# A change to a kernel

A Trainium2 kernel in Tile. Each change is traced through the code before it is run; then its result is given, and at the end why.

## The inputs

From the reference program:

~~~python
D_MODEL = 1024
BATCH = 1
SEQ = 256
DEPTH = 1
CONV_CH = 512
CONV_KERNEL = 31
ATTN_HEADS = 4
ATTN_HEAD_DIM = 64
ATTN_V_DIM = 2 * ATTN_HEAD_DIM
ATTN_WIDTH = ATTN_HEADS * ATTN_V_DIM
MIX_WIDTH = CONV_CH + ATTN_WIDTH
IN_COLS = 2 * CONV_CH + 3 * ATTN_WIDTH
N_EXPERTS = 32
TOP_K = 4
D_FF = D_MODEL
SWIGLU_LIMIT = 7.0
SWIGLU_ALPHA = 1.702
Q_BLOCK = 128
ROW_BLOCK = 256
N_MOD = 6
EPS = 1e-5
kernel_name = "hymba_conformer_diffattn_moe_adaln"
_drawn_inputs = setup_inputs
def setup_inputs(seed: int = 0) -> dict:
    key = jax.random.key(seed)
    ks = jax.random.split(key, 24)
    L, D, E = DEPTH, D_MODEL, N_EXPERTS
    n = lambda k, shape, s: jax.random.normal(k, shape, jnp.float32) * s
    return {
        "x": n(ks[0], (BATCH, SEQ, D), 1.0),
        "c": n(ks[1], (BATCH, D), 1.0),
        "w_ada": n(ks[2], (L, D, N_MOD * D), 0.5 * D ** -0.5),
        "b_ada": n(ks[3], (L, N_MOD * D), 0.02),
        "norm1_g": 1.0 + n(ks[4], (L, D), 0.02),
        "w_in": n(ks[5], (L, D, IN_COLS), D ** -0.5),
        "q_norm_g": 1.0 + n(ks[6], (L, ATTN_HEAD_DIM), 0.02),
        "k_norm_g": 1.0 + n(ks[7], (L, ATTN_HEAD_DIM), 0.02),
        "lambda_q1": n(ks[8], (L, ATTN_HEAD_DIM), 0.1),
        "lambda_k1": n(ks[9], (L, ATTN_HEAD_DIM), 0.1),
        "lambda_q2": n(ks[10], (L, ATTN_HEAD_DIM), 0.1),
        "lambda_k2": n(ks[11], (L, ATTN_HEAD_DIM), 0.1),
        "subln_g": 1.0 + n(ks[12], (L, ATTN_V_DIM), 0.02),
        "conv_w": n(ks[13], (L, CONV_KERNEL, CONV_CH), CONV_KERNEL ** -0.5),
        "conv_b": n(ks[14], (L, CONV_CH), 0.02),
        "conv_ln_g": 1.0 + n(ks[15], (L, CONV_CH), 0.02),
        "conv_ln_b": n(ks[16], (L, CONV_CH), 0.02),
        "w_out": n(ks[17], (L, MIX_WIDTH, D), MIX_WIDTH ** -0.5),
        "norm2_g": 1.0 + n(ks[18], (L, D), 0.02),
        "w_router": n(ks[19], (L, D, E), D ** -0.5),
        "b_router": n(ks[20], (L, E), 0.01),
        "w_gate_up": n(ks[21], (L, E, D, 2 * D_FF), D ** -0.5),
        "b_gate_up": n(ks[22], (L, E, 2 * D_FF), 0.02),
        "w_down": n(ks[23], (L, E, D_FF, D), D_FF ** -0.5),
        "b_down": n(jax.random.fold_in(key, 99), (L, E, D), 0.02),
    }
def setup_inputs(seed=0):
    import zlib
    import numpy as np
    out = dict(_drawn_inputs(seed))
    spreads = {}
    factors = {'norm1_g': 6.111,
     'q_norm_g': 8.0,
     'k_norm_g': 8.0,
     'lambda_q1': 3.524,
     'lambda_k1': 8.0,
     'lambda_q2': 8.0,
     'subln_g': 7.83,
     'conv_b': 8.0,
     'conv_ln_g': 8.0,
     'conv_ln_b': 8.0,
     'norm2_g': 3.878,
     'b_router': 4.593,
     'b_gate_up': 8.0,
     'b_down': 8.0}
    for name, (base, spread) in spreads.items():
        noise = np.random.default_rng([zlib.crc32(name.encode()), seed]).standard_normal(out[name].shape)
        drawn = base * np.exp(spread * noise) if base else spread * noise
        out[name] = __import__('jax').numpy.asarray(drawn.astype(out[name].dtype))
    for name, factor in factors.items():
        out[name] = (out[name] * factor).astype(out[name].dtype)
    return out
~~~

## The kernel

This version passes the check below. Parts that the changes do not touch are left out, as marked.

~~~python
import concourse.bass as bass
import concourse.tile as tile
from concourse import mybir
F32 = mybir.dt.float32
BF = mybir.dt.bfloat16
I32 = mybir.dt.int32
AF = mybir.ActivationFunctionType
OP = mybir.AluOpType
AX = mybir.AxisListType
ET = mybir.EngineType
PSUM = bass.MemoryType.PSUM
T = 256
NT = 2
KD = 8
NE = 32
EPS = 1e-5
LAM0 = 0.2
SLOPES = [2.0 ** (-2 * (h + 1)) for h in range(4)]
PC = {}
_n = 0
for _name, _w in (("c", 8), ("n1", 8), ("n2", 8), ("bada", 48), ("cw", 124), ("cb", 4), ("lg", 4), ("lb", 4),
                  ("qg", 1), ("kg", 1), ("sg", 1), ("lam", 256), ("br", 32), ("wr", 256)):
    PC[_name] = (_n, _n + _w)
    _n += _w
NPAR = _n
def hybrid_layer(tc, xT_d, par_d, ada_d, win_d, wout_d, bgu_d, bdn_d, wgu_d, wdn_d, out_d):
    nc = tc.nc
    V, A, G, TE = nc.vector, nc.scalar, nc.gpsimd, nc.tensor
    opened = []
    def pool(**kw):
        p = tc.tile_pool(reuse_waits="tile", **kw)
        r = p.__enter__()
        opened.append((r, p))
        return r
    def close(r):
        i = [j for j, (a, _) in enumerate(opened) if a is r][0]
        opened.pop(i)[1].__exit__(None, None, None)
    cp = pool(name="keep", bufs=1, side="left")
    ringA = pool(name="ringA", bufs=8, side="left")
    ringW = pool(name="ringW", bufs=4, side="left")
    mid = pool(name="mid", bufs=1, side="left")
    early = pool(name="early", bufs=1, side="right")
    par = mid.tile([128, NPAR], F32, name="par")
    nc.sync.dma_start(par, par_d)
    xT = cp.tile([128, KD, T], F32, name="xT")
    for i in range(2):
        nc.sync.dma_start(xT[:, 4 * i:4 * i + 4], xT_d[:, 4 * i:4 * i + 4])
    def pc(name, i=None, j=None):
        a, b = PC[name]
        if i is None:
            return par[:, a:b]
        return par[:, a + i:a + (i + 1 if j is None else j)]
    def chunk(src, pl=ringA):
        t = pl.tile([128, 2048], F32, name="w")
        nc.sync.dma_start(t, src)
        return t
# ... lines 57 to 63 stand in the diff
    sq1 = early.tile([128, KD, T], F32, name="hT")
    qT = early.tile([128, 4, T], F32, name="qT")
    kT = early.tile([128, 4, T], F32, name="kT")
    alibi = early.tile([128, 4, NT, T], BF, name="alibi")
    bgu = early.tile([NE, 2048], F32, name="s8")
    vt = early.tile([128, NT, 512], F32, name="vt")
    b3m = early.tile([NE, 2048], BF, name="osb")
    dist = early.tile([128, NT, T], F32, name="sqq")
    for q in range(4):
# ... lines 73 to 92 stand in the diff
    G.iota(iota, pattern=[[1, T]], base=1, channel_multiplier=0, allow_small_or_imprecise_dtypes=True)
    G.iota(dist, pattern=[[-128, NT], [1, T]], base=0, channel_multiplier=-1,
           allow_small_or_imprecise_dtypes=True)
    def rms_scale(ss, n, width, tag, between=lambda: None):
        m, r, t, u = [(cp if tag == "2" and i == 1 else mid).tile([128, width], I32 if i == 2 else F32, name=x + tag)
                      for i, x in enumerate(("rm", "rr", "rsi", "rsu"))]
        V.tensor_scalar(m, ss, 1.0 / n, EPS, op0=OP.mult, op1=OP.add)
        between()
        V.tensor_scalar(t, m.bitcast(I32), -0.5, 1597463007.0, op0=OP.mult, op1=OP.add)
        y = t.bitcast(F32)
        for i in range(3):
            V.tensor_tensor(u, y, y, OP.mult)
            between()
            V.scalar_tensor_tensor(u, u, -0.5, m, op0=OP.mult, op1=OP.mult)
            between()
            V.scalar_tensor_tensor(r if i == 2 else y, u, 1.5, y, op0=OP.add, op1=OP.mult)
            between()
        return r
    order = tc.manual_schedule(engines={ET.PE, ET.DVE, ET.Activation, ET.SP, ET.Pool})
    order.__enter__()
    zero = mid.tile([128, 512], BF, name="zero")
    V.memset(zero, 0.0)
    identf = cp.tile([128, 128], F32, name="identf")
    V.tensor_scalar(identf, dgrid, 0.0, None, op0=OP.is_equal)
# ... lines 117 to 122 stand in the diff
        V.memset(quad[32 * i:32 * i + 1], 1.0)
    ps_c = pool(name="ps_c", bufs=1, space=PSUM, side="right")
    pcr = [ps_c.tile([128, 512], F32, name=f"cr{i}") for i in range(2)]
    for i in range(8):
        TE.matmul(pcr[i % 2], zero[:, 0:128], zero, start=True, stop=True)
# ... lines 128 to 133 stand in the diff
            TE.transpose(pcr[h][:, k * 128:k * 128 + 128], cs[:, 4 * h + k:4 * h + k + 1].to_broadcast([128, 128]),
                         identf)
# ... lines 136 to 141 stand in the diff
            V.scalar_tensor_tensor(w, w, 1.0, crow, op0=OP.mult, op1=OP.mult,
                                   accum_out=modT[:, s, 2 * q + i:2 * q + i + 1])
        if 1 not in halves:
            return
        m = modT[:, s, 2 * q:2 * q + 2]
        V.tensor_add(m, m, pc("bada", 8 * s + 2 * q, 8 * s + 2 * q + 2))
    for q in range(4):
        part = slice(2 * q, 2 * q + 2)
        A.activation(sq1[:, part], xT[:, part], AF.Square)
    ssr = ps_c.tile([128, T], F32, name="ss")
    for k in range(KD):
        g = k % 4 * 32
        TE.matmul(ssr[g:g + 32], mean512[:, 0:32], sq1[:, k], start=k < 4, stop=k > 3)
    ssrow = mid.tile([128, T], F32, name="ssrow")
    A.activation(ssrow, ssr, AF.Copy)
    ss1 = ps_c.tile([128, NT], F32, name="ss")
    for t in range(NT):
        TE.matmul(ss1[:, t:t + 1], ssrow[:, t * 128:t * 128 + 128], quad, start=True, stop=True)
    a1 = mid.tile([128, KD], F32, name="a1")
# ... lines 161 to 169 stand in the diff
        TE.transpose(rb[:, t * 128:t * 128 + 128], r1[:, t:t + 1].to_broadcast([128, 128]), identf)
    hT = early.tile([128, KD, T], F32, name="hT")
    def norm_x(q):
        ks = slice(2 * q, 2 * q + 2)
        V.tensor_mul(hT[:, ks], xT[:, ks], rb[:, None, :].to_broadcast([128, 2, T]))
    def make_h(q):
        for k in range(2 * q, 2 * q + 2):
            if k % 2:
                A.activation(hT[:, k], hT[:, k], AF.Identity, scale=a1[:, k:k + 1], bias=modT[:, 0, k:k + 1])
            else:
                V.tensor_scalar(hT[:, k], hT[:, k], a1[:, k:k + 1], modT[:, 0, k:k + 1],
                                op0=OP.mult, op1=OP.add)
    pcv = [ps_c.tile([128, 2, T], F32, name=f"cv{j}") for j in range(4)]
    def conv_in(q, j):
        for g in range(2):
            for kk in range(2):
                k = 2 * q + kk
                o = kk * 1024 + g * 512 + j * 128
# ... lines 188 to 216 stand in the diff
    b3 = cp.tile([96, 2048], BF, name="b3")
    identb = mid.tile([128, 128], BF, name="identb")
    before = mid.tile([128, 128], BF, name="before")
    onesb = mid.tile([128, 128], BF, name="onesb")
    ehot = cp.tile([96, NE], BF, name="ehot")
    eh = early.tile([96, 3, NE], F32, name="eh")
# ... lines 223 to 280 stand in the diff
    pall = early.tile([128, 8, T], F32, name="s8")
    osb = early.tile([128, 8, 128], F32, name="osb")
    PQ, SQ = {}, {}
    def proj(w, t):
        PQ[w, t] = ps_s.tile([128, 512], F32, name="pq", bufs=4)
        for k in range(KD):
            TE.matmul(PQ[w, t], hT[:, k, t * 128:t * 128 + 128],
                      WI[1 + w, k // 4][:, (k % 4) * 512:(k % 4) * 512 + 512], start=k == 0, stop=k == KD - 1)
    def head_squares(w, t):
        if t == 0:
            SQ[w] = mid.tile([128, NT, 8], F32, name=f"sq{w}")
        sq = early.tile([128, 512], F32, name="sqq")
        A.activation(sq, PQ[w, t], AF.Square)
        V.tensor_reduce(SQ[w][:, t], sq.rearrange("p (g i) -> p g i", i=64), axis=AX.X, op=OP.add)
    def head_norm(w):
        r = rms_scale(SQ[w].rearrange("p a b -> p (a b)"), 64, 16, f"q{w}")
        for t in range(NT):
            qn = early.tile([128, 8, 64], F32, name="qn", bufs=2)
            V.tensor_mul(qn, PQ[w, t].rearrange("p (g i) -> p g i", i=64),
                         r[:, 8 * t:8 * t + 8, None].to_broadcast([128, 8, 64]))
            PQ[w, t] = qn
    def head_turn(w, t):
        qn = PQ[w, t]
        tp = ps_s.tile([128, 4, 128], F32, name="pt", bufs=2)
        for h in range(4):
            TE.transpose(tp[:, h], qn[:, 2 * h:2 * h + 2].rearrange("p a b -> p (a b)"), identf)
        ts = slice(t * 128, t * 128 + 128)
        A.activation((qT, kT)[w][:, :, ts], tp, AF.Copy, scale=(gq8, pc("kg"))[w])
    SC, SM = {}, {}
    def scores(h):
        SC[h] = sp = [ps_s.tile([128, NT, T], F32, name="pq", bufs=4) for c in range(2)]
        for t in range(NT):
            for c in range(2):
                cs_ = slice(64 * c, 64 * c + 64)
                TE.matmul(sp[c][:, t], qT[cs_, h, t * 128:t * 128 + 128], kT[cs_, h], start=t == 0, stop=False,
                          skip_group_check=True)
        for c in range(2):
            TE.matmul(sp[c], identb, alibi[:, h], start=False, stop=True, skip_group_check=True)
    def softmax(h):
        sp = SC.pop(h)
        nm = early.tile([128, 2, NT], F32, name="nm", bufs=2)
        for c in range(2):
            V.tensor_reduce(nm[:, c], sp[c], axis=AX.X, op=OP.max, negate=True)
        p1 = early.tile([128, NT, T], F32, name="p1", bufs=2)
        sm = early.tile([128, 2, NT], F32, name="smx", bufs=2)
        for c in range(2):
            for t in range(NT):
                A.activation(p1[:, t] if c else pall[:, 2 * h + t], sp[c][:, t], AF.Exp, bias=nm[:, c, t:t + 1],
                             accum_out=sm[:, c, t:t + 1])
        SM[h] = p1, sm
    def difference(h):
        p1, sm = SM.pop(h)
        V.reciprocal(sm, sm)
        V.tensor_mul(sm[:, 1], sm[:, 1], nlam.to_broadcast([128, NT]))
        for t in range(NT):
            p0 = pall[:, 2 * h + t]
            V.tensor_scalar(p0, p0, sm[:, 0, t:t + 1], None, op0=OP.mult)
            V.scalar_tensor_tensor(p0, p1[:, t], sm[:, 1, t:t + 1], p0, op0=OP.mult, op1=OP.add)
    PO = {}
    def turn_p(h):
        for u in (2 * h, 2 * h + 1):
            pt = ps_s.tile([128, NT, 128], F32, name="pt", bufs=2)
            for kt in range(NT):
                TE.transpose(pt[:, kt], pall[:, u, kt * 128:kt * 128 + 128], identf)
            A.activation(pall[:, u], pt.rearrange("p a b -> p (a b)"), AF.Copy)
    def attend(u):
        h = u // 2
        if u % 4 == 0:
            PO[u // 4] = ps_s.tile([128, 4, 128], F32, name="po")
        po = PO[u // 4][:, u % 4]
        for kt in range(NT):
            TE.matmul(po, pall[:, u, kt * 128:kt * 128 + 128], vt[:, kt, h * 128:h * 128 + 128], start=kt == 0, stop=kt == NT - 1)
    def head_out(i, **kw):
        sq = early.tile([128, 4, 128], F32, name="sqq")
        A.activation(sq, PO[i], AF.Square)
        ss = mid.tile([128, 4], F32, name="sso", bufs=2)
        V.tensor_reduce(ss, sq, axis=AX.X, op=OP.add)
        ro = rms_scale(ss, 128, 4, f"o{i}", **kw)
        V.tensor_mul(osb[:, 4 * i:4 * i + 4], PO[i], ro[:, :, None].to_broadcast([128, 4, 128]))
    def head_mix(h):
        pt = ps_s.tile([128, NT, 128], F32, name="pt", bufs=2)
        for t in range(NT):
# ... lines 363 to 437 stand in the diff
            o = (k % 2) * 1024 + d * 128
# ... lines 439 to 488 stand in the diff
    pattern = [ringA] * 8 + [ringB] * 7 + [ringW] * 4
    counter = [0]
    def wtile():
        pl = pattern[(counter[0]) % len(pattern)]
        counter[0] += 1
        return pl.tile([128, 2048], F32, name="w")
    def wchunk(src):
        t = wtile()
        nc.sync.dma_start(t, src)
        return t
    x2 = xT
    xtok = cp.tile([128, NT, 1024], F32, name="xtok")
    ss2 = ps_s.tile([128, 2], F32, name="po")
    pl = ps_s.tile([128, NT, NE], F32, name="pc")
    S2 = {}
    s2all = late.tile([128, T], F32, name="s2all")
    ones1 = late.tile([128, 1], F32, name="ones1")
    G.memset(ones1, 1.0)
# ... lines 507 to 516 stand in the diff
            TE.matmul(pl[:, t], x2[:, d, ts], wr[:, d], start=d == 0 and t == 0, stop=d == KD - 1,
                      skip_group_check=True)
    def squares(s2, first):
        for t in range(NT):
            TE.matmul(ss2[:, t:t + 1], s2[:, t * 128:t * 128 + 128], ones1, start=first and t == 0, stop=not first,
                      skip_group_check=True)
    def turn_x(t, q):
        px = ps_s.tile([128, 4, 128], F32, name="pt", bufs=2)
# ... lines 525 to 539 stand in the diff
    squares(s2all, True)
    route(KD - 1)
    squares(S2[7], False)
    for t in range(NT):
        turn_x(t, 1)
    warm = ps_s.tile([128, 512], F32, name="pt", bufs=2)
    for i in range(8):
        TE.matmul(warm, zero[:, 0:128], zero, start=True, stop=True)
    r2 = rms_scale(ss2, 1024, NT, "2")
    L = cp.tile([128, NT, NE], F32, name="L")
    m8 = cp.tile([128, NT, 8], F32, name="m8")
    mk = cp.tile([128, NT, NE], F32, name="mk")
    eq = mid.tile([128, NT, NE], F32, name="eq")
    need = mid.tile([128, NT], F32, name="need")
    cum = mid.tile([128, NT, NE], F32, name="cum")
    ge = cp.tile([128, NT, NE], F32, name="ge")
    nmx = cp.tile([128, NT], F32, name="nmx")
    gs = cp.tile([128, NT], F32, name="gs")
    mkb = mid.tile([128, NT, NE], BF, name="mkb")
    for t in range(NT):
        V.scalar_tensor_tensor(L[:, t], pl[:, t], r2[:, t:t + 1], rbias, op0=OP.mult, op1=OP.add)
    for t in range(NT):
        V.max(m8[:, t], L[:, t])
    fourth = m8[:, :, 3:4].to_broadcast([128, NT, NE])
    V.tensor_tensor(eq, L, fourth, OP.is_equal)
    V.tensor_tensor(mk, L, fourth, OP.is_gt)
    V.tensor_reduce(need, mk, axis=AX.X, op=OP.add, negate=True)
    for t in range(NT):
        V.tensor_tensor_scan(cum[:, t], eq[:, t], eq[:, t], 0.0, op0=OP.add, op1=OP.max)
    V.tensor_scalar(need, need, 4.0, None, op0=OP.add)
    for t in range(NT):
        V.scalar_tensor_tensor(eq[:, t], cum[:, t], need[:, t:t + 1], eq[:, t], op0=OP.is_le, op1=OP.mult)
    V.tensor_add(mkb, mk, eq)
    pp = ps_s.tile([128, 3, NE], F32, name="pt", bufs=2)
    TE.matmul(pp[:, 0], before, mkb[:, 0], start=True, stop=True)
    TE.matmul(pp[:, 1], onesb, mkb[:, 0], start=True, stop=False)
    TE.matmul(pp[:, 1], before, mkb[:, 1], start=False, stop=True)
    TE.matmul(pp[:, 2], onesb, mkb[:, 0], start=True, stop=False)
    TE.matmul(pp[:, 2], onesb, mkb[:, 1], start=False, stop=True)
    warm = ps_s.tile([128, 512], F32, name="pt", bufs=2)
# ... lines 580 to 583 left out
    V.scalar_tensor_tensor(pos, pp[:, 0:2], 1.0, mk, op0=OP.add, op1=OP.mult)
# ... lines 585 to 587 left out
    XG, S, O, PP = {}, {}, {}, {}
    def affine(dst, src, k):
        if k % 2:
            A.activation(dst, src, AF.Identity, scale=a2[:, k:k + 1], bias=sh2[:, k:k + 1])
        else:
            V.tensor_scalar(dst, src, a2[:, k:k + 1], sh2[:, k:k + 1], op0=OP.mult, op1=OP.add)
    def hots(es, name, weight):
        hot = wk.tile([128, NT, 2, 64], F32, name=name)
        for t in range(NT):
            for i, e in enumerate(es):
                V.tensor_scalar(hot[:, t, i], iota[:, 0:64], pos[:, t, e:e + 1], weight(t, e),
                                op0=OP.is_equal, op1=OP.mult)
# ... lines 600 to 602 left out
    def prep_hot(p):
        PP[p] = hots((2 * p, 2 * p + 1), "hot", lambda t, e: r2[:, t:t + 1])
        XG[p] = wk.tile([128, KD, 128], F32, name="xg", bufs=2)
    def gather(p, q, tag="misc"):
        px = ps_e.tile([128, 4, 128], F32, name=tag)
        for i in range(4):
            k = 4 * q + i
            for t in range(NT):
                TE.matmul(px[:, i], xtok[:, t, k * 128:k * 128 + 128], PP[p][:, t], start=t == 0, stop=t == NT - 1)
        return px
    def gathered(p, q, px):
        for i in range(4):
            affine(XG[p][:, 4 * q + i], px[:, i], 4 * q + i)
    def prep_s(p, hot, tag="pg"):
        px = ps_e.tile([128, NT, 128], F32, name=tag)
        for t in range(NT):
            TE.transpose(px[:, t], hot[:, t], identf)
        S[p] = wk.tile([128, NT, 128], F32, name="s", bufs=2)
        A.activation(S[p], px, AF.Copy)
    def scatter(p):
        for d in range(KD):
# ... lines 624 to 628 left out
    def bias(e, g, tag=None):
        P = ps_e.tile([128, 512], F32, name=tag or ("pg", "pu")[g])
        for n in range(2):
            o = g * 1024 + n * 512
            TE.matmul(P[64 * n:64 * n + 64], ehot[:, e:e + 1].to_broadcast([96, 64]), b3[:, o:o + 512],
                      start=True, stop=False)
        return P
    def gate_up(P, xg, W, between=None):
        for k in range(KD):
            if between:
                between(k)
            for n in range(2):
                o = (k % 2) * 1024 + n * 512
                TE.matmul(P[64 * n:64 * n + 64], xg[:, k], W[k // 2][:, o:o + 512], start=False, stop=k == KD - 1)
        return P
    def act_g(P, sg=None):
        gp = wk.tile([128, 512], F32, name="gp")
        V.tensor_scalar(gp, P, 7.0, None, op0=OP.min)
        if sg is None:
            sg = wk.tile([128, 512], F32, name="sg")
        A.activation(sg, gp, AF.Sigmoid, scale=1.702)
        V.tensor_mul(sg, gp, sg)
        return sg
    def act_u(P, sg, out=None):
# ... lines 653 to 655 left out
        V.scalar_tensor_tensor(out, y, 1.0, sg, op0=OP.add, op1=OP.mult)
        return out
    def turn(y, yT=None):
        px = ps_e.tile([128, 4, 128], F32, name="pu")
        for j in range(4):
            TE.transpose(px[:, j], y[:, j * 128:j * 128 + 128], identf)
        if yT is None:
            yT = wk.tile([128, 4, 128], F32, name="yT")
        A.activation(yT[:, 0:2], px[:, 0:2], AF.Copy)
        V.tensor_copy(yT[:, 2:4], px[:, 2:4])
# ... lines 666 to 679 left out
    def extra_hot(e, b):
        hot = wk.tile([128, NT, 64], F32, name="hx")
        for t in range(NT):
            V.tensor_scalar(hot[:, t], iota[:, 64 * b:64 * b + 64], pos[:, t, e:e + 1], r2[:, t:t + 1],
                            op0=OP.is_equal, op1=OP.mult)
        return hot
    def extra_gate(e, b, W, hot):
        xg = more2.rearrange("p (k s) -> p k s", k=KD)
        for q, tag in enumerate(("misc", "pd")):
            px = ps_e.tile([128, 4, 64], F32, name=tag)
            for i in range(4):
                k = 4 * q + i
                for t in range(NT):
                    TE.matmul(px[:, i], xtok[:, t, k * 128:k * 128 + 128], hot[:, t], start=t == 0, stop=t == NT - 1)
            for i in range(4):
                affine(xg[:, 4 * q + i], px[:, i], 4 * q + i)
        hg = more1.rearrange("p (t c s) -> p t c s", t=NT, c=2)
        for t in range(NT):
            V.tensor_scalar(hg[:, t], iota[:, None, 64 * b:64 * b + 64].to_broadcast([128, 2, 64]),
                            pos[:, t, e:e + 1], ge[:, t, e:e + 1], op0=OP.is_equal, op1=OP.mult)
        act_g(gate_up(bias(e, 0), xg, W), more3)
        px = ps_e.tile([128, NT, 128], F32, name="misc")
        for t in range(NT):
            TE.transpose(px[:, t], more1[:, t * 128:t * 128 + 128], identf)
        A.activation(more1.rearrange("p (a b) -> p a b", a=NT), px, AF.Copy)
    def extra_up(e, W):
        xg = more2.rearrange("p (k s) -> p k s", k=KD)
        act_u(gate_up(bias(e, 1, "pg"), xg, W), more3, more3)
    def extra_down(W):
        P = down(turn(more3, more2.rearrange("p (a b) -> p a b", a=4)), W)
        V.tensor_copy(more2[0:64], P[0:64])
        A.activation(more2[64:128], P[64:128], AF.Copy)
        for d in range(KD):
# ... lines 713 to 723 left out
    def expert_weights(e, again=False):
# ... lines 725 to 727 left out
        for n in range(2):
            for g in range(2):
# ... lines 730 to 733 left out
                LAST.append(t)
        return gu, LAST
    close(late)
    close(ps_s)
    close(mid)
    wk = pool(name="work", bufs=1, side="left")
    ps_y = pool(name="ps_y", bufs=1, space=PSUM, side="left")
    ps_e = pool(name="ps_e", bufs=1, space=PSUM, side="right")
# ... lines 742 to 749 left out
    PG = bias(0, 0)
    V.tensor_reduce(counts[:, NE:NE + 1], counts[:, :NE], axis=AX.X, op=OP.max)
    V.tensor_scalar(counts[:, NE + 1:], counts[:, NE - 1:NE], 64.0, counts[:, NE:NE + 1], op0=OP.add, op1=OP.max)
    V.tensor_copy(cnt, counts)
    V.tensor_scalar(nmx, m8[:, :, 0], -1.0, None, op0=OP.mult)
    for t in range(NT):
        A.activation(ge[:, t], L[:, t], AF.Exp, bias=nmx[:, t:t + 1])
    V.tensor_mul(ge, ge, mk)
    V.tensor_reduce(gs, ge, axis=AX.X, op=OP.add)
    V.reciprocal(gs, gs)
    V.tensor_mul(ge, ge, gs[:, :, None].to_broadcast([128, NT, NE]))
    bdn = wk.tile([NE, 1024], F32, name="o")
    nc.gpsimd.dma_start(bdn, bdn_d)
    gT = wk.tile([NE, T], F32, name="s", bufs=2)
    def turn_gates(k):
        if k == 6:
            pgt = ps_e.tile([128, T], F32, name="pu")
            for t in range(NT):
                TE.transpose(pgt[0:32, t * 128:t * 128 + 128], ge[:, t], identf)
            V.tensor_copy(gT, pgt[0:32])
    for e in range(NE):
        p, i = divmod(e, 2)
        W, D = expert_weights(e)
        xg = XG[p][:, :, 64 * i:64 * i + 64]
        hx = extra_hot(e, 1)
        sg = act_g(gate_up(PG, xg, W[0:4], None if e else turn_gates))
# ... lines 776 to 780 left out
        last = e == NE - 1
# ... lines 782 to 784 left out
        elif i == 1 and not last:
            hotg = gate_hots((e - 1, e))
        y = act_u(gate_up(bias(e, 1), xg, W[4:8], scatter_one if last else None), sg)
        if last:
            prep_s(p + 1, hotd, "misc")
        if e == NE - 2 or i == 1 and not last:
            prep_s(p, hotg)
        if p + 1 < NE // 2:
            px = gather(p + 1, i)
        yT = turn(y)
        if p + 1 < NE // 2:
            gathered(p + 1, i, px)
# ... lines 797 to 800 left out
        if e == 0:
            for d in range(KD):
                TE.matmul(Y[d // 2][:, d % 2], bdn[:, d * 128:d * 128 + 128], gT, start=d % 2 == 0, stop=False,
                          skip_group_check=True)
        if last:
            break
        PG = bias(e + 1, 0)
# ... lines 808 to 810 left out
        for h in range(2):
# ... lines 812 to 814 left out
            else:
                A.activation(dst, P[64:128], AF.Copy)
        with tc.If(n > 64):
            extra_down(D)
    def add_out(d):
        V.scalar_tensor_tensor(x2[:, d], Y[d // 2][:, d % 2], modT[:, 5, d:d + 1], x2[:, d],
                               op0=OP.mult, op1=OP.add)
# ... lines 822 to 824 left out
    for h in range(2):
# ... lines 826 to 830 left out
        o = wk.tile([128, 512], F32, name=("gp", "sg")[h])
        V.tensor_copy(o[:, 0:256], P[:, 0:256])
        A.activation(o[:, 256:512], P[:, 256:512], AF.Copy)
        ends.append(o)
    for d in range(KD):
# ... lines 836 to 852 left out
    with tc.If(most_n > 128):
        for e in range(NE):
            n = count(e, every)
            with tc.If(n > 128):
                W, D = expert_weights(e, True)
# ... lines 858 to 860 left out
    with tc.If(late_n > 128):
        for d in range(KD):
# ... lines 863 to 866 left out
def kernel(**inputs):
# ... lines 868 to 875 left out
    par = np.concatenate([
# ... lines 877 to 883 left out
        a["w_router"][0].reshape(8, 128, 32).transpose(1, 0, 2).reshape(128, 256)], axis=1)
# ... lines 885 to 888 left out
    arrays = {
# ... lines 890 to 894 left out
        "bgu": a["b_gate_up"][0],
# ... lines 896 to 902 left out
    args = [nc.dram_tensor(k, v.shape, mybir.dt.from_np(v.dtype), kind="ExternalInput").ap()
            for k, v in arrays.items()]
    args.append(nc.dram_tensor("out_0_dram", (128, 8, 256), F32, kind="ExternalOutput").ap())
# ... lines 906 to 910 left out
~~~

## The check

Each version is built for the chip and then run in the instruction-level simulator with its race detector on. The run must end, and the outputs must be finite and agree with the reference within bounds. A version can fail by a data race, a semaphore race, a deadlock, NaN or inf, wrong values, a read of memory that it has not written, or a refusal by the build. The simulator fills memory that was never written with NaN and refuses most reads of bytes that still belong to an earlier tile. Tile gives a tile its slot at its first write; tiles of one tag take their slots in the order in which the code first writes them, while other ready work may be reordered; a deadlock over slots is found when the kernel is built.

## Change 1, to the kernel above

~~~diff
--- before.py
+++ after.py
@@ -57,7 +57,7 @@
     ADA, WI, WO = {}, {}, {}
     def load_ada(s, q):
         ADA[s, q] = chunk(ada_d[s, q])
-    pad = early.tile([128, 4, T + 30], F32, name="pad")
+    pad = early.tile([128, 4, T + 31], F32, name="pad")
     acc = early.tile([128, 4, T], F32, name="acc")
     mean512 = early.tile([128, 128], F32, name="mean512")
     lp = early.tile([128, 2, 64], F32, name="lp")
@@ -73,20 +73,22 @@
         load_ada(1, q)
         load_ada(0, q)
         WI[0, q] = chunk(win_d[q])
-        if q == 0:
-            nc.sync.dma_start(bgu, bgu_d)
-    for w in range(2):
-        for c in range(2):
-            WI[1 + w, c] = chunk(win_d[4 + 2 * w + c])
-    for q in range(4):
-        load_ada(4, q)
+    for c in range(2):
+        WI[1, c] = chunk(win_d[4 + c])
+    load_ada(4, 0)
+    load_ada(4, 1)
+    nc.sync.dma_start(bgu, bgu_d)
+    for c in range(2):
+        WI[2, c] = chunk(win_d[6 + c])
+    load_ada(4, 2)
+    load_ada(4, 3)
     for c in range(2):
         WI[3, c] = chunk(win_d[8 + c])
-    diags = [ringW.tile([128, 2048], F32, name="w") for i in range(2)]
+    fold_w = [ringW.tile([128, 2048], F32, name="w") for i in range(2)]
     for s in (3, 2):
         for q in range(4):
             load_ada(s, q)
-    WO[1] = [chunk(wout_d[1, c], ringW) for c in range(2)]
+    WO[0] = [chunk(wout_d[0, c], ringW) for c in range(2)]
     dgrid = mid.tile([128, 128], I32, name="dgrid")
     G.iota(dgrid, pattern=[[1, 128]], base=0, channel_multiplier=-1)
     iota = cp.tile([128, T], F32, name="iota")
@@ -117,6 +119,12 @@
     V.memset(mean512, 1.0 / 512)
     V.memset(pad[:, :, 0:15], 0.0)
     V.memset(pad[:, :, 15 + T:], 0.0)
+    fold = mid.tile([128, 32], F32, name="fold")
+    V.tensor_add(fold, identf[:, 0:32], identf[:, 32:64])
+    V.tensor_add(fold, fold, identf[:, 64:96])
+    V.tensor_add(fold, fold, identf[:, 96:128])
+    cwp = mid.tile([128, 4, 32], F32, name="cwp")
+    V.memset(cwp[:, :, 31:], 0.0)
     quad = mid.tile([128, 1], F32, name="quad")
     V.memset(quad, 0.0)
     for i in range(4):
@@ -128,6 +136,7 @@
     cs = mid.tile([128, KD], F32, name="cs")
     A.activation(cs, pc("c"), AF.Sigmoid)
     V.tensor_mul(cs, cs, pc("c"))
+    V.tensor_copy(cwp[:, :, 0:31], pc("cw").rearrange("p (j i) -> p j i", i=31))
     crow = cp.tile([128, 1024], F32, name="crow")
     for h in range(2):
         for k in range(4):
@@ -136,6 +145,20 @@
     for h in range(2):
         A.activation(crow[:, 512 * h:512 * h + 512], pcr[h], AF.Copy)
     modT = cp.tile([128, 6, KD], F32, name="modT")
+    pcw = ps_c.tile([128, 4, 32], F32, name="ss")
+    cwq = cwp.rearrange("p j (g s) -> p (j g) s", s=4)
+    for b in range(4):
+        for i in range(4):
+            TE.matmul(pcw[32 * i:32 * i + 32, b], identf[32 * b:32 * b + 32, 32 * b:32 * b + 32],
+                      cwq[32 * b:32 * b + 32, :, i], start=True, stop=True)
+    cwr = mid.tile([128, 4, 4, 8], F32, name="cwr")
+    A.activation(cwr.rearrange("p b j g -> p b (j g)"), pcw, AF.Copy)
+    def make_folds(i):
+        V.tensor_tensor(fold_w[i].rearrange("p (n b c) -> p n b c", b=4, c=32),
+                        fold[:, None, None, :].to_broadcast([128, 16, 4, 32]),
+                        cwr[:, :, 2 * i:2 * i + 2].rearrange("p b j g -> p (j g) b")[:, :, :, None]
+                        .to_broadcast([128, 16, 4, 32]), OP.mult)
+    make_folds(1)
     def mod(s, q, halves=(0, 1)):
         for i in halves:
             w = ADA[s, q][:, i * 1024:i * 1024 + 1024]
@@ -161,9 +184,9 @@
     def scale1(q):
         ks = slice(2 * q, 2 * q + 2)
         V.scalar_tensor_tensor(a1[:, ks], modT[:, 1, ks], 1.0, pc("n1", 2 * q, 2 * q + 2), op0=OP.add, op1=OP.mult)
+    r1 = rms_scale(ss1, 2, NT, "1")
     mod(1, 0)
     scale1(0)
-    r1 = rms_scale(ss1, 2, NT, "1")
     mod(0, 0)
     rb = ps_c.tile([128, T], F32, name="rb")
     for t in range(NT):
@@ -188,29 +211,23 @@
                 TE.matmul(pcv[j][:, g], WI[0, q][:, o:o + 128], hT[:, k], start=k == 0 and g == 0,
                           stop=k == KD - 1, skip_group_check=True)
     JS = (2, 3, 1, 0)
-    todo = [(j, i) for j in JS[:3] for i in range(31)]
-    dtodo, ptodo = list(range(31)), list(range(31))
-    def taps(n):
-        for _ in range(min(n, len(todo))):
-            j, i = todo.pop(0)
-            x, w = pad[:, j, i:i + T], pc("cw", 31 * j + i)
-            if i == 0:
-                V.tensor_scalar(acc[:, j], x, w, pc("cb", j), op0=OP.mult, op1=OP.add)
-            else:
-                V.scalar_tensor_tensor(acc[:, j], x, w, acc[:, j], op0=OP.mult, op1=OP.add)
-    def diag(i):
-        return diags[i // 16][:, i % 16 * 128:i % 16 * 128 + 128]
-    def make_diags(n):
-        for _ in range(min(n, len(dtodo))):
-            i = dtodo.pop(0)
-            A.activation(diag(i), identf, AF.Copy, scale=pc("cw", i))
-    CV = []
-    def pe_taps(n):
-        if not CV:
-            CV.append(ps_s.tile([128, T], F32, name="pc"))
-        for _ in range(min(n, len(ptodo))):
-            i = ptodo.pop(0)
-            TE.matmul(CV[0], diag(i), pad[:, 0, i:i + T], start=i == 0, stop=i == 30)
+    XS = {}
+    def spread(j):
+        XS[j] = early.tile([128, 4, T + 28], F32, name="xs", bufs=2)
+        for b in range(4):
+            px = ps_s.tile([128, T + 28], F32, name="pt", bufs=2)
+            for i in range(4):
+                TE.matmul(px[32 * i:32 * i + 32], identf[32 * b:32 * b + 32, 32 * b:32 * b + 32],
+                          pad[32 * b:32 * b + 32, j, i:i + T + 28], start=True, stop=True)
+            A.activation(XS[j][:, b], px, AF.Copy)
+    def conv(j):
+        pcn = ps_s.tile([128, T], F32, name="pc")
+        for g in range(8):
+            for b in range(4):
+                o = (j % 2 * 8 + g) * 128 + b * 32
+                TE.matmul(pcn[32 * b:32 * b + 32], fold_w[j // 2][:, o:o + 32], XS[j][:, b, 4 * g:4 * g + T],
+                          start=g == 0, stop=g == 7)
+        A.activation(acc[:, j], pcn, AF.Identity, bias=pc("cb", j))
     tiny = mid.tile([128, 1], F32, name="tiny")
     def table(f):
         A.activation(tiny, identf[:, 0:1], f)
@@ -223,58 +240,31 @@
     lam = mid.tile([128, 2], F32, name="lam")
     gq8 = mid.tile([128, 1], F32, name="gq8")
     sg8 = mid.tile([128, 1], F32, name="sg8")
-    norm_x(0)
-    make_h(0)
-    A.activation(b3[0:32], bgu, AF.Copy)
-    A.activation(dist, dist, AF.Abs)
-    V.tensor_sub(bgu, bgu, b3[0:32])
-    norm_x(1)
-    V.tensor_scalar(identb, dgrid, 0.0, None, op0=OP.is_equal)
-    V.tensor_scalar(before, dgrid, 0.0, None, op0=OP.is_gt)
-    V.memset(onesb, 1.0)
-    for j in JS:
-        conv_in(0, j)
-    mod(1, 1)
-    scale1(1)
-    mod(0, 1)
-    make_h(1)
-    A.activation(b3m, bgu, AF.Copy)
-    for h in range(2):
-        A.activation(alibi[:, h], dist, AF.Copy, scale=-SLOPES[h])
-    norm_x(2)
-    norm_x(3)
-    V.tensor_sub(bgu, bgu, b3m)
-    for j in JS:
-        conv_in(1, j)
-    for q in (2, 3):
-        mod(1, q)
-        scale1(q)
-        mod(0, q)
+    for q in range(4):
+        if q:
+            mod(1, q)
+            scale1(q)
+            mod(0, q)
+        norm_x(q)
         make_h(q)
-        if q == 2:
-            A.activation(b3[32:64], b3m, AF.Copy)
-            A.activation(b3[64:96], bgu, AF.Copy)
+        if q == 0:
+            A.activation(dist, dist, AF.Abs)
+        elif q == 1:
+            for h in range(2):
+                A.activation(alibi[:, h], dist, AF.Copy, scale=-SLOPES[h])
+        elif q == 2:
             for h in range(2, 4):
                 A.activation(alibi[:, h], dist, AF.Copy, scale=-SLOPES[h])
-            for i in range(3):
-                V.tensor_scalar(eh[:, i], dgrid[:96, :NE], -32.0 * i, None, op0=OP.is_equal)
-            V.tensor_add(eh[:, 0], eh[:, 0], eh[:, 1])
-            V.tensor_add(ehot, eh[:, 0], eh[:, 2])
-            for i in range(2):
-                V.tensor_mul(lp[:, i], pc("lam", 128 * i, 128 * i + 64), pc("lam", 128 * i + 64, 128 * i + 128))
-            V.tensor_reduce(lam, lp, axis=AX.X, op=OP.add)
-            make_diags(12)
-            V.tensor_scalar(gq8, pc("qg"), 0.125, None, op0=OP.mult)
-            V.tensor_scalar(sg8, pc("sg"), 1.0 - LAM0, None, op0=OP.mult)
         else:
             table(AF.Sigmoid)
         for j in JS:
             conv_in(q, j)
             if q == 3:
-                sg = early.tile([128, T], F32, name="sg", bufs=3)
+                sg = early.tile([128, T], F32, name="qn", bufs=2)
                 A.activation(sg, pcv[j][:, 1], AF.Sigmoid)
                 V.tensor_mul(pad[:, j, 15:15 + T], pcv[j][:, 0], sg)
-                taps(4)
+                if j == JS[1]:
+                    make_folds(0)
     close(ps_c)
     ps_s = pool(name="ps_s", bufs=1, space=PSUM, side="right")
     mixT = mid.tile([128, KD, T], F32, name="mixT")
@@ -363,75 +353,105 @@
             TE.transpose(pt[:, t], osb[:, 2 * h + t], identf)
         A.activation(mixT[:, 4 + h], pt.rearrange("p a b -> p (a b)"), AF.Copy, scale=sg8)
     proj(0, 0)
-    taps(12)
-    make_diags(8)
+    spread(2)
     head_squares(0, 0)
+    mod(4, 0)
+    V.tensor_scalar(identb, dgrid, 0.0, None, op0=OP.is_equal)
+    V.tensor_scalar(before, dgrid, 0.0, None, op0=OP.is_gt)
+    V.memset(onesb, 1.0)
     proj(0, 1)
-    taps(14)
-    make_diags(11)
+    conv(2)
+    spread(3)
+    A.activation(b3[0:32], bgu, AF.Copy)
+    mod(4, 1)
     head_squares(0, 1)
+    head_norm(0)
     proj(1, 0)
-    head_norm(0)
-    mod(4, 0)
+    conv(3)
+    spread(1)
+    V.tensor_sub(bgu, bgu, b3[0:32])
+    A.activation(b3m, bgu, AF.Copy)
+    for t in range(NT):
+        head_turn(0, t)
+    V.tensor_scalar(gq8, pc("qg"), 0.125, None, op0=OP.mult)
+    V.tensor_scalar(sg8, pc("sg"), 1.0 - LAM0, None, op0=OP.mult)
+    mod(4, 2)
     head_squares(1, 0)
+    V.tensor_sub(bgu, bgu, b3m)
+    A.activation(b3[32:64], b3m, AF.Copy)
+    A.activation(b3[64:96], bgu, AF.Copy)
     proj(1, 1)
-    for q in range(1, 4):
-        mod(4, q)
-    taps(4)
-    head_turn(0, 0)
-    head_turn(0, 1)
+    spread(0)
+    mod(4, 3)
+    for i in range(2):
+        V.tensor_mul(lp[:, i], pc("lam", 128 * i, 128 * i + 64), pc("lam", 128 * i + 64, 128 * i + 128))
+    V.tensor_reduce(lam, lp, axis=AX.X, op=OP.add)
     head_squares(1, 1)
+    head_norm(1)
     A.activation(lam, lam, AF.Exp)
     nlam = mid.tile([128, 1], F32, name="nlam")
     V.tensor_sub(nlam, lam[:, 1:2], lam[:, 0:1])
     V.tensor_scalar(nlam, nlam, -LAM0, None, op0=OP.add)
     proj(2, 0)
-    head_norm(1)
+    for t in range(NT):
+        head_turn(1, t)
+    scores(0)
+    A.activation(vt[:, 0], PQ[2, 0], AF.Copy)
     mod(3, 0)
-    mod(3, 1)
-    head_turn(1, 0)
-    head_turn(1, 1)
-    A.activation(vt[:, 0], PQ[2, 0], AF.Copy)
-    scores(0)
     proj(2, 1)
-    taps(8)
     softmax(0)
     A.activation(vt[:, 1], PQ[2, 1], AF.Copy)
     scores(1)
-    taps(8)
+    mod(3, 1, (0,))
     difference(0)
-    pe_taps(8)
+    conv(1)
     softmax(1)
     turn_p(0)
-    taps(6)
+    scores(2)
+    mod(3, 1, (1,))
     difference(1)
-    scores(2)
-    pe_taps(8)
+    conv(0)
+    WO[1] = [chunk(wout_d[1, c], ringW) for c in range(2)]
+    for q in range(4):
+        load_ada(5, q)
+    mu = ps_s.tile([128, T], F32, name="pc")
+    for j in JS:
+        TE.matmul(mu, mean512, acc[:, j], start=j == JS[0], stop=j == JS[-1])
+    softmax(2)
     turn_p(1)
-    softmax(2)
     for u in range(4):
         attend(u)
-    taps(6)
+    scores(3)
+    V.tensor_sub(acc, acc, mu[:, None, :].to_broadcast([128, 4, T]))
+    sqc = early.tile([128, 4, T + 31], F32, name="pad")
+    A.activation(sqc[:, :, :T], acc, AF.Square)
     difference(2)
-    scores(3)
-    pe_taps(8)
+    softmax(3)
+    vsr = ps_s.tile([128, T], F32, name="pc")
+    for j in range(4):
+        TE.matmul(vsr[32 * j:32 * j + 32], mean512[:, 0:32], sqc[:, j, :T], start=True, stop=True)
+    vrow = mid.tile([128, T], F32, name="ssrow")
+    A.activation(vrow, vsr, AF.Copy)
+    vs = ps_s.tile([128, 2], F32, name="pc")
+    for t in range(NT):
+        TE.matmul(vs[:, t:t + 1], vrow[:, t * 128:t * 128 + 128], quad, start=True, stop=True)
     turn_p(2)
-    softmax(3)
+    rv = rms_scale(vs, 1, NT, "c")
+    rbc = ps_s.tile([128, T], F32, name="pc")
+    for t in range(NT):
+        TE.transpose(rbc[:, t * 128:t * 128 + 128], rv[:, t:t + 1].to_broadcast([128, 128]), identf)
+    difference(3)
+    table(AF.Sigmoid)
+    for j in range(4):
+        V.tensor_mul(acc[:, j], acc[:, j], rbc)
+        A.activation(sqc[:, j, :T], acc[:, j], AF.Sigmoid, scale=pc("lg", j), bias=pc("lb", j))
+        V.tensor_scalar(acc[:, j], acc[:, j], pc("lg", j), pc("lb", j), op0=OP.mult, op1=OP.add)
+    for j in range(4):
+        V.tensor_mul(mixT[:, j], acc[:, j], sqc[:, j, :T])
     head_out(0)
-    difference(3)
-    pe_taps(7)
-    A.activation(acc[:, 0], CV[0], AF.Identity, bias=pc("cb", 0))
-    WO[0] = [chunk(wout_d[0, c], ringW) for c in range(2)]
-    for q in range(4):
-        load_ada(5, q)
     turn_p(3)
-    taps(93)
     for u in range(4, 8):
         attend(u)
-    for h in range(2):
-        head_mix(h)
-    head_out(1)
-    table(AF.Sigmoid)
     po4 = [ps_s.tile([128, 2, T], F32, name="pq", bufs=4) for i in range(4)]
     def out_proj(d, i, ks, first=False, last=False):
         for k in ks:
@@ -439,50 +459,35 @@
             TE.matmul(po4[d // 2][:, d % 2], WO[i][k // 2][:, o:o + 128], mixT[:, 4 * i + k],
                       start=first and k == 0 and d % 2 == 0, stop=last and k == 3, skip_group_check=True)
     a2 = cp.tile([128, KD], F32, name="a2")
-    for d in range(KD):
-        out_proj(d, 1, (0, 1), True)
-    mu = ps_s.tile([128, T], F32, name="pc")
-    for j in JS:
-        TE.matmul(mu, mean512, acc[:, j], start=j == JS[0], stop=j == JS[-1])
-    for h in (2, 3):
+    for d in range(2):
+        out_proj(d, 0, range(4), True)
+    head_out(1)
+    for h in range(2):
         head_mix(h)
     mod(3, 2)
-    V.tensor_sub(acc, acc, mu[:, None, :].to_broadcast([128, 4, T]))
-    sqc = early.tile([128, 4, T + 30], F32, name="pad")
-    A.activation(sqc[:, :, :T], acc, AF.Square)
+    for d in range(2, 6):
+        out_proj(d, 0, range(4), True)
     V.scalar_tensor_tensor(a2, modT[:, 4], 1.0, pc("n2"), op0=OP.add, op1=OP.mult)
     wr = mid.tile([128, KD, NE], F32, name="wr")
     V.tensor_mul(wr, pc("wr").rearrange("p (k e) -> p k e", e=NE), a2[:, :, None].to_broadcast([128, KD, NE]))
-    mod(2, 0)
-    for d in range(2):
-        out_proj(d, 1, (2, 3))
-    vs = ps_s.tile([128, 2], F32, name="po")
-    for t in range(NT):
-        for j in range(4):
-            TE.matmul(vs[:, t:t + 1], sqc[:, j, t * 128:t * 128 + 128], mean512[:, 0:1], start=j == 0, stop=j == 3)
-    rv = rms_scale(vs, 1, NT, "c")
-    for d in range(2, 5):
-        out_proj(d, 1, (2, 3))
-    rbc = ps_s.tile([128, T], F32, name="pt", bufs=2)
-    for t in range(NT):
-        TE.transpose(rbc[:, t * 128:t * 128 + 128], rv[:, t:t + 1].to_broadcast([128, 128]), identf)
-    for j in range(4):
-        V.tensor_mul(acc[:, j], acc[:, j], rbc)
-        A.activation(sqc[:, j, :T], acc[:, j], AF.Sigmoid, scale=pc("lg", j), bias=pc("lb", j))
-        V.tensor_scalar(acc[:, j], acc[:, j], pc("lg", j), pc("lb", j), op0=OP.mult, op1=OP.add)
-    for j in range(4):
-        V.tensor_mul(mixT[:, j], acc[:, j], sqc[:, j, :T])
-    for d in range(5, KD):
-        out_proj(d, 1, (2, 3))
-    mod(2, 1)
     mod(3, 3)
+    for h in (2, 3):
+        head_mix(h)
+    for d in (6, 7):
+        out_proj(d, 0, range(4), True)
     sh2 = modT[:, 3]
     rbias = mid.tile([128, NE], F32, name="rbias")
     sb = ps_s.tile([128, NE], F32, name="pc")
     for k in range(KD):
         TE.matmul(sb, sh2[:, k:k + 1].to_broadcast([128, 128]), pc("wr", 32 * k, 32 * k + 32),
                   start=k == 0, stop=k == KD - 1)
+    mod(2, 0)
+    mod(2, 1)
     V.tensor_add(rbias, sb, pc("br"))
+    for i in range(3):
+        V.tensor_scalar(eh[:, i], dgrid[:96, :NE], -32.0 * i, None, op0=OP.is_equal)
+    V.tensor_add(eh[:, 0], eh[:, 0], eh[:, 1])
+    V.tensor_add(ehot, eh[:, 0], eh[:, 2])
     close(early)
     ringB = pool(name="ringB", bufs=7, side="right")
     late = pool(name="late", bufs=1, side="right")
@@ -507,10 +512,11 @@
     def residual(d):
         V.scalar_tensor_tensor(x2[:, d], po4[d // 2][:, d % 2], modT[:, 2, d:d + 1], xT[:, d],
                                op0=OP.mult, op1=OP.add)
-        S2[d] = late.tile([128, T], F32, name="s2", bufs=2)
+        if d:
+            S2[d] = late.tile([128, T], F32, name="s2", bufs=2)
         A.activation(S2[d] if d else s2all, x2[:, d], AF.Square)
-        if 0 < d < 7:
-            G.tensor_tensor(s2all, s2all, S2[d], OP.add)
+    def add_squares(d):
+        V.tensor_add(s2all, s2all, S2[d])
     def route(d):
         for t in range(NT):
             ts = slice(t * 128, t * 128 + 128)
@@ -525,15 +531,17 @@
         for i in range(4):
             TE.transpose(px[:, i], x2[:, 4 * q + i, t * 128:t * 128 + 128], identf)
         A.activation(xtok[:, t, q * 512:q * 512 + 512], px.rearrange("p a b -> p (a b)"), AF.Copy)
+    MODS = {0: (2, 2), 1: (2, 3), 3: (5, 0), 4: (5, 1), 6: (5, 2), 5: (5, 3)}
     before_d = None
-    MODS = {0: (2, 2), 1: (2, 3), 3: (5, 0), 4: (5, 1), 6: (5, 2), 5: (5, 3)}
     for d in (0, 1, 2, 3, 4, 6, 5, 7):
-        out_proj(d, 0, range(4), last=True)
+        out_proj(d, 1, range(4), last=True)
         residual(d)
         if d in MODS:
             mod(*MODS[d])
         if before_d is not None:
             route(before_d)
+            if before_d:
+                add_squares(before_d)
         before_d = d
         if d in (6, 7):
             turn_x(d - 6, 0)
~~~

### Trace

1. Hunks in order:
   - `pad` grows to T+31 columns.
   - The loads of `WI[1..2]`, `ada 4` and `bgu` are reordered. `diags` becomes `fold_w`, and `WO[0]` is loaded first.
   - `fold`, `cwp`, `pcw` (tag "ss"), `cwr` and `make_folds` are new.
   - `r1` moves up. `spread`/`conv` (tags "xs", "pt", "pc") replace `taps`, `diag` and `pe_taps`.
   - The block around `norm_x` is rewritten: the writes of `identb`, `before`, `onesb`, `b3`, `ehot`, `lam`, `gq8` and `sg8` leave it. `sg` takes tag "qn".
   - The attention sequence is reordered. Layer norm goes through `vsr`/`vrow`/`quad`. `out_proj` swaps its halves.
   - `G.tensor_tensor` on `s2all` becomes `add_squares` on Vector.

2. Index check of the new convolution. `spread` reads `pad[..., i:i+T+28]`; at i=3 this ends at 287 = T+31, the new width. `V.memset(pad[:, :, 15+T:])` covers columns 271 to 286. `conv` at g=7 reads XS columns 28 to 283 of 284. XS row 32s+r holds pad row 32b+r shifted by s, and `fold_w` holds `cwr[p, b, j, g]`, which is the weight of tap 4g+s. The 32nd tap is zeroed by `V.memset(cwp[:, :, 31:], 0.0)`. For j=3, `o` = (8+g)*128+b*32 in `fold_w[1]`; for j=0 it lies in `fold_w[0]`. The values are right.

3. PSUM banks. `ps_c` has cr0, cr1, ss, rb and cv0..3, eight in all. `ps_s` has pq×4, pt×2, po and pc, also eight. `px` is 284*4 = 1136 bytes, within one 2 KiB bank. The four b groups of `pcn` sit in separate quadrants, so one group's `start` does not clear another's bits.

4. Can row tiles collide in `pcw`? For b=0 and b=1 the stationary operand sits at rows 0-31 and 32-63, and both write `pcw[32*i:32*i+32, b]`, so the same bank and quadrant. The Trainium skill's page on PSUM says that writes from different row tiles of one tiling mode into one bank × quadrant raise a collision, and queue order alone does not keep them apart. The b=0,i=0 and b=1,i=0 matmuls are only four instructions apart. This is a real hazard on the chip; whether the simulator models it is not shown. `spread` gives each b its own `px`, so it avoids this.

5. Ring slots. ringA loads in order: 0-11 for ada 1/0 and WI0, 12-13 WI1, 14-15 ada 4, 16-17 WI2, 18-19 ada 4, 20-21 WI3, 22-25 ada 3, 26-29 ada 2, 30-33 ada 5. With loads 0-12 released, at the latest by `proj(0, 1)`, load 20 has a slot; `proj(2, 0)` comes later. With loads 0-21 released, at the latest by `proj(2, 1)`, load 29 has a slot. Load 33 needs load 25, released by `mod(3, 3)`. ringW has WO[0]×2 and fold_w×2; WO[1] takes the fold slots after `conv(0)`. No cycle is found.

6. "pq" slots: PQ00, 01, 10, 11; PQ20 takes a slot freed by `head_norm(0)`; scores(0) takes slots freed by both norms. scores(1) waits for `softmax(0)` and the copy of PQ20, both queued earlier. "xs" has 2 buffers: `spread(1)` follows `conv(3)` and `spread(0)` is the second live tile. No wait runs backwards.

7. Space, with 32-byte padding:
   - keep is about 27904 including guesses for the left-out `pos` and counts, the rings 98304, and mid about 19104 (fold, cwp and cwr add 1152).
   - early: 4608+4096+512+512+8192+4096+4096+4096+8192+4096+4096+2048+384+4096+64+64+4096+9088 = 66432.
   - The total is about 211744 against about 208 KiB. It fits by roughly 1.2 KiB, but left-out lines keep this from being exact.

8. Moved writes, name by name. `identb` is written after `proj(0, 0)` and read by `scores(0)`. `b3` rows and `bgu` finish before `softmax(0)` writes `pall` in tag "s8". `ehot` is written before `close(early)` and read by `bias`. `lam` gets its reduce before `A.activation(lam, lam, AF.Exp)`. `nlam` is ready before `difference(0)`. `sg8` is written long before `head_mix`.

9. Who writes `gq8`, and when? The removed block held `V.tensor_scalar(gq8, pc("qg"), 0.125, None, op0=OP.mult)` at q == 2, before any projection. The new text has, after `A.activation(b3m, bgu, AF.Copy)`:
   `for t in range(NT): head_turn(0, t)`
   and only then `V.tensor_scalar(gq8, pc("qg"), 0.125, ...)`.
   `head_turn(0, t)` ends in `A.activation((qT, kT)[w][:, :, ts], tp, AF.Copy, scale=(gq8, pc("kg"))[w])`. With w=0 the scale is `gq8`.

10. Does any line close it? `gq8 = mid.tile([128, 1], F32, name="gq8")` only makes the tile, and a tile gets its slot at its first write. The printed kernel and diff hold no other write of `gq8`. Dependencies follow code order, so the later Vector write is ordered after these two reads (t=0 and t=1), not before. Both reads therefore meet a tile with no data. This holds on every schedule.

11. Remaining places. `vsr` puts chunk j in quadrant j, and `quad` has ones at rows 0, 32, 64 and 96, so `vs` is the full mean square; `rv` and `rbc` follow. `out_proj(d, 0, range(4), True)` opens each bank at even d, and the second half ends with `last=True`. `osb` 0-3 come from `head_out(0)` before `head_mix(0..1)`, and 4-7 from `head_out(1)` before `head_mix(2..3)`. `add_squares` runs for 1, 2, 3, 4, 6 and 5, and `S2[7]` goes through `squares`. These hold.

12. Weighing. The `gq8` read before its only write is certain. The `pcw` row-tile collision comes earlier in time but rests on the simulator modelling it, and the space sum appears to fit. The forecast is a read of never-written memory at `head_turn(0, 0)`.

Verdict before the run: it reads memory that it has not written, or goes out of bounds (chance of passing: 4 in 100).

### Result

The version failed with a data race.

~~~text
PsumBankConflict: PSUM bank conflict (core 0): PE WRITE(ss_209) and the earlier PE WRITE(ss_209) both use PSUM bank 2, partitions 0-31, and nothing orders them: the earlier instruction is PE instruction #25 and engine PE is only synchronized with PE instructions through #0. PSUM collision: two Tensor Engine matmuls from different row tiles (stationary operands at SBUF partitions 0 and 32, tiling mode 32x32) write the same PSUM bank quadrant (partitions 0-31 and 0-31) without ordering. The PE array runs different row tiles of one tiling mode concurrently; on trn2 this is NRT error 1004 (PSUM_COLLISION) at 4 or more fp32 columns per matmul and silently wrong sums at 1-2 columns.
Prior Instruction I-210 :  PE Matmult wait:S[DVE_49]>=16 out=[dt.float32@ss_209_set:[[128, 32], [1, 32]]] in=[dt.float32@cwp_172_set:[[128, 32], [4, 32]], dt.float32@identf_163_set:[[128, 32], [1, 32]]] start_tensor_calc=True stop_tensor_calc=True tile_size=(32, 32) tile_position=(0, 0) 
Current Instruction I-214 :  PE Matmult out=[dt.float32@ss_209_set+32:[[128, 32], [1, 32]]] in=[dt.float32@cwp_172_set+4096:[[128, 32], [4, 32]], dt.float32@identf_163_set+4128:[[128, 32], [1, 32]]] start_tensor_calc=True stop_tensor_calc=True tile_size=(32, 32) tile_position=(32, 0) 
~~~

## Trying a fix

Step 4 found it: instructions I-210 (`b`=0, tile position 0) and I-214 (`b`=1, position 32) both write partitions 0-31 of `ss_209`'s bank 2. Each `b` needs its own bank; `cv0` to `cv3` are idle there. Step 9's late `gq8` write is mended too.

~~~diff
--- before.py
+++ after.py
@@ -146,12 +146,13 @@
         A.activation(crow[:, 512 * h:512 * h + 512], pcr[h], AF.Copy)
     modT = cp.tile([128, 6, KD], F32, name="modT")
-    pcw = ps_c.tile([128, 4, 32], F32, name="ss")
+    pcw = [ps_c.tile([128, 32], F32, name=f"cv{b}") for b in range(4)]
     cwq = cwp.rearrange("p j (g s) -> p (j g) s", s=4)
     for b in range(4):
         for i in range(4):
-            TE.matmul(pcw[32 * i:32 * i + 32, b], identf[32 * b:32 * b + 32, 32 * b:32 * b + 32],
+            TE.matmul(pcw[b][32 * i:32 * i + 32], identf[32 * b:32 * b + 32, 32 * b:32 * b + 32],
                       cwq[32 * b:32 * b + 32, :, i], start=True, stop=True)
     cwr = mid.tile([128, 4, 4, 8], F32, name="cwr")
-    A.activation(cwr.rearrange("p b j g -> p b (j g)"), pcw, AF.Copy)
+    for b in range(4):
+        A.activation(cwr[:, b].rearrange("p j g -> p (j g)"), pcw[b], AF.Copy)
     def make_folds(i):
         V.tensor_tensor(fold_w[i].rearrange("p (n b c) -> p n b c", b=4, c=32),
@@ -372,7 +373,7 @@
     V.tensor_sub(bgu, bgu, b3[0:32])
     A.activation(b3m, bgu, AF.Copy)
+    V.tensor_scalar(gq8, pc("qg"), 0.125, None, op0=OP.mult)
     for t in range(NT):
         head_turn(0, t)
-    V.tensor_scalar(gq8, pc("qg"), 0.125, None, op0=OP.mult)
     V.tensor_scalar(sg8, pc("sg"), 1.0 - LAM0, None, op0=OP.mult)
     mod(4, 2)
~~~

Each row tile now writes a bank of its own, and `conv_in` takes those banks only after the Scalar copies have released them. The PSUM count stays at eight, and SBUF space is unchanged. `gq8` is written before `head_turn(0, t)` reads it. The remaining risk is a later fault that the first stop hid; the waits traced through "pt", "pc", "pq" and "xs" all run forwards, so a pass is likely. Chance of passing: 86 in 100.

The patched version passed the check.

The run confirms that the patched version passes; it was not run on a chip. Giving each `b` its own bank cures the collision at the cost of three more Scalar copies. "Each `b` needs its own bank" is too strong: stationary and moving slices over all 128 rows would put every `b` in one row tile. No run tested the `gq8` move alone, so it rests on the code. Of the waits that the forecast calls traced, step 6 traces those of "pq" and "xs"; no printed step traces those of "pt" and "pc". No other place to mend shows in the printed lines.

## Why change 1 failed

The Trainium skill's PSUM page decides it: TensorE writes from different row tiles of one tiling mode into one bank and quadrant collide, disjoint columns included, unless software keeps them apart. The message says that the PE array runs such row tiles concurrently, so queue order does not do it. Before the change, `diag(i)` spanned all rows, and `scores`, which does slice rows by `c`, writes a separate `sp[c]`. A chip would be harmed: each matmul writes 32 fp32 columns, above the 4 at which the page measured error 1004.

The trace in hindsight. Step 4 held the right fault. Step 12 then set it aside as resting "on the simulator modelling it", though the check names a race detector. The collision needs no special timing to be unordered, and `pcw` is issued long before `head_turn(0, 0)`, so a data race had to rank first.

Step 4's word on `spread` is incomplete: tag "pt" has two buffers, so `b`=2 takes the slot of `b`=0; the `A.activation(XS[j][:, b], px, AF.Copy)` that must read it first keeps the writes apart.

Steps 9 and 10 stand by the code: `gq8` is read by `head_turn(0, t)` before its only write. No run showed that second fault, since the race stopped the first run. The patched version writes `gq8` ahead of the reads, so it does not have it.

To carry over. When a change slices a matmul's stationary operand at different start partitions, check whether the outputs share a bank and quadrant; disjoint columns and queue order do not separate row tiles of one tiling mode, while separate banks or a wait between the writes do. Rank such a race by where it is issued against any later certain fault.
